# A change to a kernel

A Trainium2 kernel in Tile. Each change is traced through the code before it is run; then its result is given, and at the end why.

## The inputs

From the reference program:

~~~python
D_MODEL = 1024
BATCH = 1
SEQ = 1024
DEPTH = 1
DEC_BATCH = 8
DEC_SEQ = 4
PAST_LEN = 256
PAGE_SIZE = 128
SB_HEADS = 8
SB_HEAD_DIM = D_MODEL // 16
SB_DIM = SB_HEADS * SB_HEAD_DIM
SB_Q_BLOCK = 128
SB_BIAS_LO = -7.0
SB_BIAS_HI = -5.0
GDN_HEADS = 4
GDN_HEAD_DIM = D_MODEL // 8
GDN_DIM = GDN_HEADS * GDN_HEAD_DIM
CONV_WIDTH = 4
CONV_DIM = 3 * GDN_DIM
GDN_CHUNK = 64
D_FF = 4 * D_MODEL
NORM_EPS = 1e-6
L2_EPS = 1e-6
IN_SPLITS = (SB_DIM, SB_DIM, SB_DIM, CONV_DIM, GDN_DIM, GDN_HEADS, GDN_HEADS, D_MODEL, D_MODEL)
IN_DIM = sum(IN_SPLITS)
kernel_name = "stickbreak_gdn_parallel_hybrid_step"
F32 = jnp.float32
~~~

The reference program's inputs, by name, type and shape:

~~~text
x_prompt: float32 [1, 1024, 1024]
x_sample: float32 [8, 4, 1024]
cache_k: float32 [1, 20, 128, 8, 64]
cache_v: float32 [1, 20, 128, 8, 64]
page_table: int32 [8, 2]
state_conv: float32 [1, 8, 3, 1536]
state_ssm: float32 [1, 8, 4, 128, 128]
norm_mix_w: float32 [1, 1024]
w_in: float32 [1, 1024, 5640]
sb_bias: float32 [1, 8]
conv_w: float32 [1, 4, 1536]
a_log: float32 [1, 4]
dt_bias: float32 [1, 4]
gdn_norm_w: float32 [1, 128]
w_pa: float32 [1, 512, 1024]
w_pb: float32 [1, 512, 1024]
w_o: float32 [1, 1024, 1024]
norm_mlp_w: float32 [1, 1024]
w_up: float32 [1, 1024, 4096]
w_down: float32 [1, 4096, 1024]
norm_final_w: float32 [1024]
~~~

## The kernel

This version passes the check below. Parts that the changes do not touch are left out, as marked.

~~~python
# ... lines 1 to 4 stand in the diff
from concourse.masks import make_identity
from concourse._compat import with_exitstack
F32 = mybir.dt.float32
F32R = mybir.dt.float32r
I32 = mybir.dt.int32
I64 = mybir.dt.int64
AF = mybir.ActivationFunctionType
ALU = mybir.AluOpType
AX = mybir.AxisListType
PSUM = bass.MemoryType.PSUM
DRAM = bass.MemoryType.DRAM
P = 128
D = 1024
NP = 1024
NS = 32
T = NP + NS
# ... lines 21 to 24 left out
KT = D // P
FF = 4096
# ... lines 27 to 29 left out
NC = NP // P
EPS = 1e-6
L2_EPS = 1e-6
@with_exitstack
def hybrid_step(ctx, tc, x_prompt, x_sample, cache_k, cache_v, page_table, state_conv, state_ssm,
                norm_mix_w, w_in, sb_bias, conv_w, a_log, dt_bias, gdn_norm_w, w_pa, w_pb, w_o,
                norm_mlp_w, w_up, w_down, norm_final_w,
                y_prompt, y_sample, nk_prompt, nv_prompt, nk_sample, nv_sample,
                ncv_prompt, ncv_sample, nss_prompt, nss_sample, dbg=None):
    nc = tc.nc
    V, S_, G, PE, SY = nc.vector, nc.scalar, nc.gpsimd, nc.tensor, nc.sync
    def pool(name, bufs=1, stack=ctx, side=None, space=None):
        kw = {} if space is None else {"space": space}
        if side is not None:
            kw["side"] = side
        return stack.enter_context(tc.tile_pool(name=name, bufs=bufs, reuse_waits="tile", **kw))
# ... lines 46 to 51 stand in the diff
    psd = pool("psd", 2, space=PSUM)
    psf = pool("psf", 2, space=PSUM)
    psg = pool("psg", 2, space=PSUM)
    pst = pool("pst", 2, space=PSUM)
    def stage(wp, name):
        return wp.tile([P, 8 * P + 16], F32, tag="wst", name=name, bufs=1)[:, 0:8 * P].rearrange("p (k c) -> p k c", k=8)
    def dtile(name, f=False):
        if f:
            return psf.tile([P, 512], F32, tag="f", name=name)
        return psd.tile([P, 512], F32, tag="d", name=name)
    def gtile(name):
        return psg.tile([P, 512], F32, tag="g", name=name)
    def ttile(name):
        return pst.tile([P, 512], F32, tag="t", name=name)
    gctx = ExitStack()
    uc = pool("uc", stack=gctx, side="right")
    gw = pool("gw", stack=gctx, side="right")
    sctx = ExitStack()
    sp = pool("sp", 2, stack=sctx, side="right")
# ... lines 71 to 75 left out
    nc.scalar.dma_start(vrow[64:65, :], gdn_norm_w)
    nc.scalar.dma_start(vrow[65:73, :], norm_final_w.rearrange("(k p) -> k p", p=P))
    winv = w_in[0].rearrange("(k p) n -> p k n", p=P)
    xns, w0s = [], []
    for t in range(9):
        xn = sp.tile([P, D], F32, tag="xn", name=f"xn{t}", bufs=7)
        n = P if t < 8 else NS
        SY.dma_start(xn[:n], x_prompt[0, t * P:(t + 1) * P, :] if t < 8 else x_sample.rearrange("s t d -> (s t) d"))
        xns.append(xn)
        if t == 1:
            SY.dma_start(nmb, norm_mix_w.to_broadcast([P, D]))
        if t in (1, 3, 5):
            wp = wpool if t == 1 else gw if t == 5 else sp
            st = stage(wp, f"ws_u0{t}")
            col = {1: 2048, 3: 1536, 5: 2560}[t]
            SY.dma_start(st, winv[:, :, col:col + P])
# ... lines 92 to 97 stand in the diff
    V.memset(powc[:, 0:1], -0.5)
    V.memset(powc[:, 1:2], 0.5)
    def tr(out, in_, k=P):
        return PE.transpose(out, in_, ident[:k, :k])
    def rpow(out, in_, which, n):
        G.tensor_tensor(out, in_, powc[: out.shape[0], which:which + 1].to_broadcast([out.shape[0], n]), op=ALU.pow)
    wq = [None]
    def load_w(src, name, wp=wpool, st=None):
        nk = 8 if st is not None else src.shape[1]
        if st is None:
            st = stage(wp, f"ws_{name}")
            stv = st if nk == 8 else st.rearrange("p a b -> p (a b)").rearrange("p (k c) -> p k c", k=nk)
            wq[0] = SY.dma_start(stv, src)
        hi = wp.tile([P, 8, P], F32R, tag="wh", name=f"wh_{name}")
        lo = wp.tile([P, 8, P], F32R, tag="wl", name=f"wl_{name}")
        with tc.high_priority():
            S_.activation(hi, st, AF.Copy)
            V.tensor_tensor(lo, st, hi.bitcast(F32), op=ALU.subtract)
# ... lines 116 to 125 left out
    def spill(name):
        if dbg is not None and name in dbg:
            return dbg[name]
        return dr.tile([KT, P, T], F32, name=name)
# ... lines 130 to 161 left out
    xctx = ExitStack()
    zctx = ExitStack()
    zp = pool("zp", stack=zctx)
    xp = pool("xp", stack=xctx)
# ... lines 166 to 169 left out
    fk = pool("fk", stack=xctx)
    w0 = []
    for t in range(9):
# ... lines 173 to 176 left out
        S_.activation(junk[:n], xn[:n], AF.Square, accum_out=sst_[:n, t:t + 1])
# ... lines 178 to 182 left out
        for hf in range(2):
# ... lines 184 to 189 left out
            S_.activation(xh_, pv[:, :, :n], AF.Copy)
            V.tensor_tensor(xlc[cc][:, hf * 4:hf * 4 + 4, co:co + n], pv[:, :, :n], xh_.bitcast(F32), op=ALU.subtract)
        if t in (1, 3, 5):
            w0.append(load_w(None, f"u0{t}", gw if t == 5 else wpool, w0s[t // 2]))
# ... lines 194 to 199 left out
    sctx.close()
    def proj(jobs, f=False, wp=wpool, ws=None):
        if ws is None:
            ws = [load_w(winv[:, :, col:col + P], name, wp) for col, name, _ in jobs]
        for c, (o, n) in enumerate(CX):
# ... lines 205 to 210 left out
    def fetch_w(col):
        ahead_w[col] = stage(wpool, f"ws_c{col}")
        SY.dma_start(ahead_w[col], winv[:, :, col:col + P])
    def proj_steps(col, name, evac, done, next_col=None):
        ws = []
        def step(c, o, n):
            if not ws:
                if col not in ahead_w:
                    fetch_w(col)
                ws.append(load_w(None, name, st=ahead_w[col]))
# ... lines 221 to 229 left out
        return [lambda c=c, o=o, n=n: step(c, o, n) for c, (o, n) in enumerate(CX)]
    gk = pool("gk", stack=gctx, side="right")
# ... lines 232 to 237 left out
    G.affine_select(triu, triu, pattern=[[1, P]], compare_op=ALU.is_ge, fill=0.0, base=0, channel_multiplier=-1)
# ... lines 239 to 259 left out
        S_.activation(ax, ax, AF.Exp, scale=-1.0)
        S_.activation(ax, ax, AF.Ln, bias=1.0)
# ... lines 262 to 265 left out
    def decays():
# ... lines 267 to 273 left out
        V.tensor_tensor(wab[:, :, 32:40], wabr, wab[:, :, 0:8].bitcast(F32), op=ALU.subtract)
        for c, (o, n) in enumerate(CX):
# ... lines 276 to 304 left out
        V.tensor_tensor(egcf, eglf, cgf, op=ALU.subtract)
# ... lines 306 to 311 left out
        SY.dma_start(cg_d.rearrange("h c p -> c h p"), cgT)
    def conv_job(i, name):
        up = uc.tile([P, NP + 3], F32, tag="up", name=f"up{name}", bufs=2)
        V.memset(up[:, 0:3], 0.0)
        cv = uc.tile([P, NP + 8], F32, tag="cv", name=f"cv{name}", bufs=3)[:, 0:NP]
        def evac(c, o, n, pt):
            if c < 3:
                S_.activation(up[:, 3 + o:3 + o + n], pt[:, :n], AF.Copy)
                return
            m = NP - o
            S_.activation(up[:, 3 + o:3 + NP], pt[:, :m], AF.Copy)
            V.tensor_copy(us[:, i, :, 3:7], pt[:, m:n].rearrange("p (s t) -> p s t", s=8))
            V.tensor_scalar(cv, up[:, 0:NP], cwv(0, i), None, op0=ALU.mult)
            for j in range(1, 4):
                V.scalar_tensor_tensor(cv, up[:, j:j + NP], cwv(j, i), cv, op0=ALU.mult, op1=ALU.add)
            G.tensor_copy(cvs[:, i, 24:27], up[:, NP:NP + 3])
# ... lines 328 to 334 stand in the diff
                S_.activation(z, z, AF.Silu)
                G.tensor_copy(zs[:, h, :], z[:, NP:T])
                SY.dma_start(z_d[h], z[:, 0:NP])
        return 3072 + h * P, f"z{h}", evac
    def tr8(src, name, mk=ttile):
        ts_ = []
        for hf in range(2):
            pt = mk(f"t8_{name}_{hf}")
            for c in range(4):
                tr(pt[:, c * P:(c + 1) * P], src[:, (hf * 4 + c) * P:(hf * 4 + c + 1) * P])
            ts_.append(pt)
        return ts_
    def c8(ap):
        return ap.rearrange("p (c f) -> p c f", f=P)
    def gdn_head(h):
        (jk, kT), (jq, qT), (jv, vT) = conv_job(4 + h, f"k{h}"), conv_job(h, f"q{h}"), conv_job(8 + h, f"v{h}")
# ... lines 351 to 360 left out
        for i, (src, tag) in enumerate(((kT, "ms"), (qT, "tv"))):
            sq = gk.tile([P, NP], F32, tag=tag, name=f"sq{i}{h}")
            S_.activation(sq, src, AF.Square)
# ... lines 364 to 373 left out
        for a in range(4):
            rs = slice(32 * a, 32 * a + 32)
# ... lines 376 to 383 left out
        s1 = gk.tile([P, NC], F32, tag="s1", name=f"s1{h}", bufs=2)
        s2 = gk.tile([P, NC], F32, tag="s2", name=f"s2{h}", bufs=2)
        s3 = gk.tile([P, NC], F32, tag="s3", name=f"s3{h}", bufs=2)
        V.tensor_tensor(s1, rk, beta[:, :, h], op=ALU.mult)
# ... lines 388 to 393 left out
        for c in range(NC):
            sl = slice(c * P, (c + 1) * P)
            S_.activation(E1[:, sl], E1[:, sl], AF.Abs, bias=ncg[:, c, h:h + 1])
        S_.activation(E1, E1, AF.Exp, scale=-1.0)
        G.affine_select(c8(E2), c8(E1), pattern=[[0, NC], [1, P]], compare_op=ALU.is_ge, fill=0.0, base=0,
                        channel_multiplier=-1)
        G.affine_select(c8(E1), c8(E1), pattern=[[0, NC], [-1, P]], compare_op=ALU.is_gt, fill=0.0, base=0,
                        channel_multiplier=1)
        for c0 in range(0, NC, 2):
            pt = ttile(f"kk{h}_{c0}")
            for c in (c0, c0 + 1):
                sl = slice(c * P, (c + 1) * P)
# ... lines 406 to 408 left out
            for c in (c0, c0 + 1):
                sl = slice(c * P, (c + 1) * P)
# ... lines 411 to 414 left out
        for hf, pt in enumerate(tr8(kT, f"k{h}")):
            S_.activation(kn[:, hf * 512:(hf + 1) * 512], pt, AF.Copy)
# ... lines 417 to 423 left out
        G.memset(tv, 0.0)
        G.affine_select(tv, tv, pattern=[[1, 32], [-1, 32]], compare_op=ALU.not_equal, fill=1.0, base=0,
                        channel_multiplier=0)
        for k in range(31):
# ... lines 428 to 432 left out
            V.tensor_tensor(tv[:, k + 1:32, 0:k + 1], tv[:, k + 1:32, 0:k + 1], o3, op=ALU.subtract)
        SY.dma_start(tv_d[h].rearrange("b c i j -> (b c) (i j)"), tv.rearrange("s i j -> s (i j)"))
        t32 = gk.tile([P, NP], F32, tag="t32", name=f"t32{h}")
        G.memset(t32, 0.0)
# ... lines 437 to 440 left out
        for hf, pt in enumerate(tr8(vT, f"v{h}")):
            V.tensor_tensor(c8(vb[:, hf * 512:(hf + 1) * 512]), c8(pt),
                            s1[:, hf * 4:hf * 4 + 4].unsqueeze(2).to_broadcast([P, 4, P]), op=ALU.mult)
# ... lines 444 to 446 left out
        V.tensor_tensor(qe, qT, qe, op=ALU.mult)
# ... lines 448 to 450 left out
        cs_ = [slice(c * P, (c + 1) * P) for c in range(NC)]
        xf = gk.tile([P, NC, 32], F32, tag="tv", name=f"xf{h}")
        p1, p2 = gtile(f"l1{h}").rearrange("p (c f) -> p c f", f=64), gtile(f"l2{h}").rearrange("p (c f) -> p c f", f=64)
        halves = [(slice(64 * a, 64 * a + 32), slice(64 * a + 32, 64 * a + 64)) for a in range(2)]
# ... lines 455 to 457 left out
        for ra, rb in halves:
            S_.activation(xf[ra], p1[ra, :, 0:32], AF.Copy)
# ... lines 460 to 477 left out
        for r in range(2):
            S_.activation(every(x2, r), both(p3, r), AF.Copy)
# ... lines 480 to 483 left out
        for hf in range(2):
            hs = slice(hf * 512, (hf + 1) * 512)
            p5 = gtile(f"wt{h}_{hf}")
            for i in range(4):
                c = hf * 4 + i
                kb = gk.tile([P, P], F32, tag="kb", name=f"kb{h}_{c}", bufs=2)
                V.tensor_scalar(kb, kn[:, cs_[c]], s3[:, c:c + 1], None, op0=ALU.mult)
                PE.matmul(p5[:, i * P:(i + 1) * P], lhsT=kb, rhs=U[:, cs_[c]], start=True, stop=True)
            S_.activation(nw[:, hs], p5, AF.Copy, scale=-1.0)
# ... lines 493 to 495 left out
        for c in range(NC):
            sl = slice(c * P, (c + 1) * P)
# ... lines 498 to 504 left out
            S_.activation(yv, p6[:, 0:P], AF.Copy)
# ... lines 506 to 516 left out
            S_.activation(on[:, sl], p7[:, 0:P], AF.Copy)
            S_.activation(jk_, p7[:, 0:P], AF.Square, accum_out=f_[:, c:c + 1])
# ... lines 519 to 522 left out
        V.tensor_tensor(f_, f_, rq2, op=ALU.mult)
        V.tensor_scalar(f_, f_, 1.0 / P, EPS, op0=ALU.mult, op1=ALU.add)
        V.reciprocal(f_, f_)
        V.tensor_tensor(f_, f_, rq2, op=ALU.mult)
        rpow(f_, f_, 1, NC)
        for c in range(NC):
            sl = slice(c * P, (c + 1) * P)
            V.tensor_scalar(on[:, sl], on[:, sl], f_[:, c:c + 1], None, op0=ALU.mult)
        for hf, pt in enumerate(tr8(on, f"o{h}", gtile)):
            sl = slice(hf * 512, hf * 512 + 512)
# ... lines 533 to 536 left out
    gctx.close()
    bctx = ExitStack()
    bk = pool("bk", stack=bctx, side="right")
# ... lines 540 to 542 left out
    G.iota(rowi, pattern=[[0, 16]], base=0, channel_multiplier=1)
    V.tensor_scalar(idx, idx, P, None, op0=ALU.mult)
    V.tensor_tensor(idx, idx, rowi, op=ALU.add)
# ... lines 546 to 548 left out
    def keys(s):
        kg = bk.tile([P, 2, 512], F32, tag="kg", name=f"kg{s}", bufs=2)
        for pg in range(2):
            G.indirect_dma_start(kg[:, pg, :], None, ckf, bass.IndirectOffsetOnAxis(ap=idx[:, 2 * s + pg:2 * s + pg + 1], axis=0))
        kt = bk.tile([P, 4, 260], F32, tag="kts", name=f"kts{s}", bufs=4)
        for p2 in range(2):
# ... lines 555 to 558 left out
            S_.activation(kt[:, 2 * p2:2 * p2 + 2, 0:256], pt.rearrange("p (a f) -> p a f", a=2), AF.Copy)
        kts_[s] = kt
    def values(s):
        vgs[s] = bk.tile([P, 2, 512], F32, tag="vg", name=f"vg{s}", bufs=4)
        for pg in range(2):
            G.indirect_dma_start(vgs[s][:, pg, :], None, cvf, bass.IndirectOffsetOnAxis(ap=idxv[:, 2 * s + pg:2 * s + pg + 1], axis=0))
# ... lines 565 to 567 left out
    def values_at(mark, ss):
        with tc.issue_after(mark.ins):
# ... lines 570 to 572 left out
    dctx = ExitStack()
    dk = pool("dk", stack=dctx, side="right")
    blkf = blk.rearrange("p b t -> p (b t)")
    V.memset(blk, 1.0)
    G.affine_select(blk, blk, pattern=[[-4, 32], [0, 4]], compare_op=ALU.is_ge, fill=0.0, base=0, channel_multiplier=1)
    G.affine_select(blk, blk, pattern=[[4, 32], [0, 4]], compare_op=ALU.is_ge, fill=0.0, base=3, channel_multiplier=-1)
    G.affine_select(ublk, blkf, pattern=[[1, P]], compare_op=ALU.is_ge, fill=0.0, base=0, channel_multiplier=-1)
    G.affine_select(lblk, blkf, pattern=[[-1, P]], compare_op=ALU.is_gt, fill=0.0, base=0, channel_multiplier=1)
# ... lines 581 to 583 left out
    G.affine_select(ms8, ms8, pattern=[[1, NSEQ], [-1, NSEQ], [0, 4]], compare_op=ALU.not_equal, fill=1.0, base=0,
# ... lines 585 to 598 left out
    G.tensor_copy(cvs[:, :, 0:24].rearrange("p i (s j) -> p i s j", s=8), us[:, :, :, 4:7])
    for b in range(3):
# ... lines 601 to 604 left out
        S_.activation(cvo, pt[0:27, :], AF.Copy)
        bs = slice(b * 512, (b + 1) * 512)
# ... lines 607 to 612 left out
    for i, src in enumerate((qd, kd, vd)):
        tr(ptn[:, i * P:(i + 1) * P], src)
    qkv = dk.tile([P, 3 * P], F32, name="dqkv")
    S_.activation(qkv, ptn[:, 0:3 * P], AF.Copy)
# ... lines 617 to 620 left out
    V.tensor_reduce(dss, sq2, axis=AX.X, op=ALU.add)
    V.tensor_scalar(dss, dss, L2_EPS, None, op0=ALU.add)
# ... lines 623 to 635 left out
    V.tensor_scalar(gb, ones, dg_, None, op0=ALU.mult)
# ... lines 637 to 646 left out
    V.tensor_scalar(dE, pcd[:, 0:P], dcg[:, 0:1], None, op0=ALU.subtract)
    S_.activation(dE, dE, AF.Abs)
    S_.activation(dE, dE, AF.Exp, scale=-1.0)
    dE1 = dk.tile([P, P], F32, name="dE1")
    V.tensor_tensor(dE1, dE, lblk, op=ALU.mult)
    V.tensor_tensor(dE, dE, ublk, op=ALU.mult)
# ... lines 653 to 655 left out
    V.tensor_tensor(degc, dcg[:, 1:2], dcg[:, 0:1], op=ALU.subtract)
# ... lines 657 to 660 left out
    V.tensor_tensor(ds1, drk, db_, op=ALU.mult)
    V.tensor_tensor(ds2, drk2, db_, op=ALU.mult)
# ... lines 663 to 675 left out
    for i, i0 in enumerate((4, 0)):
# ... lines 677 to 689 left out
    for it in range(3):
        py = gtile(f"dy{it}")
        PE.matmul(py[:, 0:P], lhsT=dMT, rhs=dy, start=True, stop=True)
        dy = dk.tile([P, P], F32, tag="dyt", name=f"dyt{it}", bufs=2)
        mark = V.tensor_tensor(dy, dr_, py[:, 0:P], op=ALU.subtract)
# ... lines 695 to 702 left out
    S_.activation(dj, don, AF.Square, accum_out=df)
    V.tensor_tensor(df, df, drq2, op=ALU.mult)
    V.tensor_scalar(df, df, 1.0 / P, EPS, op0=ALU.mult, op1=ALU.add)
    V.reciprocal(df, df)
    V.tensor_tensor(df, df, drq2, op=ALU.mult)
    rpow(df, df, 1, 1)
    V.tensor_scalar(don, don, df, None, op0=ALU.mult)
# ... lines 710 to 714 left out
    SY.dma_start(o_d[4:8, :, NP:T].rearrange("h p c -> p h c"), dot)
    dkp = dk.tile([P, P], F32, name="dkp")
    V.tensor_scalar(dkp, knd, degc, None, op0=ALU.mult)
# ... lines 718 to 723 left out
    for hf in range(2):
        pts = [(gtile if h % 2 == 0 else ttile)(f"dst{h}{hf}") for h in range(GH)]
        for h in range(GH):
            hs = slice(32 * h, 32 * h + 32)
            PE.matmul(pts[h], lhsT=dkp[hs, :], rhs=vexp[hs, 4 * hf:4 * hf + 4, :].rearrange("p s v -> p (s v)"),
# ... lines 729 to 733 left out
    dctx.close()
# ... lines 735 to 737 left out
    for p in range(4):
        for nm, col, keep_s in (("q", 0, qsT), ("k", 512, ksT), ("v", 1024, vsT)):
            hi = lo = f = None
            if nm != "q":
                f = fk.tile([P, T], F32, tag="ft", name=f"{nm}f{p}", bufs=NFT)
# ... lines 743 to 746 left out
            def ev(c, o, n, pt, f=f, hi=hi, lo=lo, keep_s=keep_s[:, p, :]):
                m = min(n, NP - o)
                with tc.high_priority():
                    if hi is not None:
                        S_.activation(hi[:, o:o + m], pt[:, :m], AF.Copy)
                    if lo is not None:
                        V.tensor_tensor(lo[:, o:o + m], pt[:, :m], hi[:, o:o + m].bitcast(F32), op=ALU.subtract)
                    if f is not None:
                        S_.activation(f[:, o:o + m], pt[:, :m], AF.Copy)
# ... lines 756 to 758 left out
            if nm != "q":
                nt = fk.tile([P, NP], F32, tag="ft", name=f"nt{nm}{p}", bufs=NFT)
                for hf, pt in enumerate(tr8(f, f"n{nm}{p}", lambda n_: dtile(n_, True))):
                    S_.activation(nt[:, hf * 512:(hf + 1) * 512], pt, AF.Copy)
# ... lines 763 to 766 left out
            if nm == "k":
                lo = f[:, 0:NP]
                V.tensor_tensor(lo, lo, hi.bitcast(F32), op=ALU.subtract)
            if nm != "v":
                for dst, src in zip(q_d if nm == "q" else k_d, (hi.bitcast(F32), lo)):
                    SY.dma_start(dst[p], src)
    brow = bk.tile([P, 1], F32, name="brow")
    t48 = bk.tile([P, 8], F32, name="t48")
    V.tensor_tensor(t48, sbb, m84, op=ALU.mult)
    V.tensor_reduce(brow, t48, axis=AX.X, op=ALU.add)
# ... lines 777 to 785 left out
    V.tensor_tensor(sel, sgrp.unsqueeze(2).to_broadcast([P, 4, 4]), m4.unsqueeze(1).to_broadcast([P, 4, 4]), op=ALU.mult)
    pns = [ttile("pks_n"), ttile("pvs_n")]
    nats = []
    for nm, srcT, pt, dst in (("k", ksT, pns[0], nk_sample), ("v", vsT, pns[1], nv_sample)):
# ... lines 790 to 792 left out
        S_.activation(t_, pt[0:NS, :], AF.Copy)
        SY.dma_start(dst[0].rearrange("s t h d -> (s t) (h d)"), t_)
        nats.append(t_)
# ... lines 796 to 803 left out
    def fetch_head(p, rs, tiles):
        for r in range(2):
            for tl, src in zip(tiles, (q_d[r], k_d[0], k_d[1])):
                SY.dma_start(tl[64 * r:64 * r + 64].bitcast(F32), src[p, rs])
        return tiles
    head0 = fetch_head(0, slice(0, 64), [zp.tile([P, NP], F32R, tag="zz", name="qs0")]
                       + [fk.tile([P, NP], F32R, tag="ft", name=f"{nm}0", bufs=NFT) for nm in ("kh", "kl")])
    for g in range(2):
# ... lines 812 to 834 left out
        V.tensor_tensor(ds_, ds_, dp, op=ALU.mult)
# ... lines 836 to 844 left out
        S_.activation(dw.rearrange("p a b -> p (a b)"), pw[:, 0:2 * P], AF.Copy)
        dwn = bk.tile([32, P], F32, tag="dwn", name=f"dwn{g}")
        S_.activation(dwn, pw[0:32, 2 * P:3 * P], AF.Copy)
        pav = ttile(f"dav{g}")
        for pg in range(3):
            for s4 in range(4):
                rs = slice(32 * s4, 32 * s4 + 32)
# ... lines 852 to 862 left out
    SY.dma_start(o_d[0:4, :, NP:T].rearrange("h p c -> p h c"), osT)
    bctx.close()
    actx = ExitStack()
    ak = pool("ak", 2, stack=actx, side="right")
    LAG = 4
    def attn_load(hh):
        p, a = hh // 2, hh % 2
        rs = slice(64 * a, 64 * a + 64)
        return fetch_head(p, rs, [ak.tile([P, NP], F32R, tag=nm, name=f"{nm}{hh}") for nm in ("qs", "kh", "kl")])
    def scores(blk):
# ... lines 873 to 875 left out
        qsl = slice(i * P, n)
# ... lines 877 to 883 left out
        G.affine_select(s[:, qsl], s[:, qsl], pattern=[[-1, P]], compare_op=ALU.is_gt, fill=0.0, base=0,
                        channel_multiplier=1)
        am = ak.tile([P, NP], F32, tag="am", name=f"am{hh}_{i}", bufs=2)
        G.tensor_scalar(am[:, :n], s[:, :n], -1.0, 1.0, op0=ALU.mult, op1=ALU.add)
# ... lines 888 to 892 left out
    def transposed(blk, s):
        hh, i = blk
        wt = ak.tile([P, NP], F32, tag="wt", name=f"wt{hh}_{i}", bufs=3)
        for b0 in range(0, i + 1, 4):
# ... lines 897 to 900 left out
            S_.activation(wt[:, b0 * P:(b0 + bn) * P], pt[:, :bn * P], AF.Copy)
# ... lines 902 to 907 left out
    def values_of(blk):
# ... lines 909 to 911 left out
        if hh < 6:
# ... lines 913 to 917 left out
            rs = slice(64 * a, 64 * a + 64)
# ... lines 919 to 925 left out
            S_.activation(oTs[hh][:, m, :], po[:, 0:P], AF.Copy)
# ... lines 927 to 934 left out
        for b in range(i + 1):
            for x in range(2):
                rs = slice(64 * x, 64 * x + 64)
                PE.matmul(po[rs, 0:P], lhsT=vn[:, b, rs], rhs=wts[6 + x, i][:, b * P:(b + 1) * P], start=(b == 0), stop=(b == i))
        cs_ = slice(i * P, (i + 1) * P)
        S_.activation(oah3[:, cs_], po[:, 0:P], AF.Copy)
        V.tensor_tensor(oal3[:, cs_], po[:, 0:P], oah3[:, cs_].bitcast(F32), op=ALU.subtract)
# ... lines 942 to 948 left out
        hh, _ = blks[x]
# ... lines 950 to 954 left out
    def stage_b(x, fill):
        ahead = state[min(x + LAG, NB - 1)][1]
        with tc.issue_after(ahead.ins):
            wts[blks[x]], last = transposed(blks[x], state[x][0])
        if x:
            with tc.issue_after(last.ins):
# ... lines 961 to 972 left out
    def gate_steps(j, b):
        gt = fk.tile([P, T], F32, tag="ft", name=f"gt{b}_{j}", bufs=NFT)
# ... lines 975 to 1003 left out
    for x, (j, b) in enumerate(gjobs[11:]):
        for c in range(len(CX)):
            fills.append(lambda j=j, b=b, c=c: gate_step(j, b, c))
            t = 4 * x + c
            if t % 2 == 1 and t >= 3:
                fills.append(lambda t=(t - 3) // 2: residual_step(t))
    pipeline(0, SPLIT, fills)
    ofb0 = zp.tile([P, 4, 256], F32, tag="zz", name="ofb0")
    SY.dma_start(ofb0, o_d[4:8, :, 0:256].rearrange("k p c -> p k c"))
    xctx.close()
    tbctx = ExitStack()
    oa3 = pool("oa3", stack=tbctx)
    oah3 = oa3.tile([P, T], F32R, name="oah3")
    oal3 = oa3.tile([P, T], F32R, name="oal3")
    tbp = pool("tbp", stack=tbctx)
    z2p = pool("z2p", stack=tbctx)
    ofs = oa3.tile([P, NS], F32, name="ofs")
    SY.dma_start(ofs, o_d[3, :, NP:T])
    S_.activation(oah3[:, NP:T], ofs, AF.Copy)
    V.tensor_tensor(oal3[:, NP:T], ofs, oah3[:, NP:T].bitcast(F32), op=ALU.subtract)
    wpav = w_pa[0].rearrange("(k p) n -> p k n", p=P)
    wpbv = w_pb[0].rearrange("(k p) n -> p k n", p=P)
    def dense4(pt, w_, jj, xh_, xl_, n):
        cs_ = slice(jj * P, (jj + 1) * P)
        dense(pt, [w_[0][:, k, cs_] for k in range(4)], [w_[1][:, k, cs_] for k in range(4)], xh_, xl_, n)
# ... lines 1029 to 1034 stand in the diff
        obl[c] = obp.tile([P, 4, CX[c][1]], F32R, name=f"obl{c}")
    for c in range(len(CX)):
        ob_tiles(c)
    for c, (o, n) in enumerate(CX):
        if c == 0:
            st = ofb0
        else:
            if c == 1:
                st = z2p.tile([P, 4, 288], F32, tag="zz", name="ofb1")[:, :, 0:256]
            elif c == 2:
                st = obp.tile([P, 4, 256], F32, name="ofb2")
            else:
                st = z2p.tile([P, 4, 288], F32, tag="zz", name="ofb3")
            mark = SY.dma_start(st, o_d[4:8, :, o:o + n].rearrange("k p c -> p k c"))
        with tc.high_priority():
            S_.activation(obh[c], st, AF.Copy)
            V.tensor_tensor(obl[c], st, obh[c].bitcast(F32), op=ALU.subtract)
# ... lines 1052 to 1055 left out
    def pb_step(j, c, first):
# ... lines 1057 to 1060 left out
        if jp and first:
            with tc.issue_after(mark.ins), tc.issue_after(wq[0].ins):
# ... lines 1063 to 1068 left out
    steps = [lambda j=j, c=c, f=(x == 0): pb_step(j, c, f) for j in range(KT) for x, c in enumerate(range(4))]
# ... lines 1070 to 1072 left out
    for k in range(2):
        st = zp.tile([P, T], F32, tag="zz", name="ofa0") if k == 0 else z2p.tile([P, 4 * 288], F32, tag="zz", name="ofa1")[:, 0:T]
        SY.dma_start(st, o_d[k])
        ofa.append(st)
    obctx.close()
    actx.close()
    oactx = ExitStack()
    oap = pool("oap", stack=oactx)
    woctx = ExitStack()
    wop = pool("wop", 2, stack=woctx, side="right")
    def pad(tp_, words, name):
        G.memset(tp_.tile([P, words], F32, name=name, bufs=1), 0.0)
    pad(wop, 16, "wgap")
    mctx = ExitStack()
    mp = pool("mp", stack=mctx, side="right")
    gaps = ExitStack()
    gap = pool("gap", 2, stack=gaps, side="right")
    oA = [None] * 3 + [(oah3, oal3)]
    for k in range(3):
        oh = oap.tile([P, T], F32R, name=f"oah{k}")
        ol = oap.tile([P, T], F32R, name=f"oal{k}")
        if k == 2:
            st = oap.tile([P, T], F32, name="ofa2")
# ... lines 1096 to 1098 left out
        S_.activation(oh, st, AF.Copy)
        V.tensor_tensor(ol, st, oh.bitcast(F32), op=ALU.subtract)
        oA[k] = (oh, ol)
    HN = T // 2
    QG, GO, HP, MP = (256, 272), (0, 256), 576, 544
    CQ = [(h, g, h * HN + GO[g], QG[g]) for h in range(2) for g in range(2)]
    ks = (3, 0, 1, 2)
    ms_ = []
    for jp in range(4):
        wa = load_w(wpav[:, :, jp * 256:(jp + 1) * 256], f"pa{jp}")
        for jj in range(2):
# ... lines 1110 to 1112 left out
            ga = gap.tile([P, T], F32, tag="ga", name=f"ga{j}")
            SY.dma_start(ga, gA_d[j])
            for c, (h, g, o, n) in reversed(list(enumerate(CQ))):
                pt = dtile(f"pa{j}_{c}", f=(c % 2 == 1))
                cs_ = slice(jj * P, (jj + 1) * P)
                dense(pt, [wa[0][:, k, cs_] for k in ks], [wa[1][:, k, cs_] for k in ks],
                      [oA[k][0][:, o:o + n] for k in ks], [oA[k][1][:, o:o + n] for k in ks], n)
                g_ = ga[:, o:o + n]
                V.tensor_tensor(g_, pt[:, :n], g_, op=ALU.mult)
                V.tensor_tensor(g_, g_, tbs[j][:, o:o + n], op=ALU.add)
                mo = mh[:, h, GO[g]:GO[g] + n]
                S_.activation(mo, g_, AF.Copy)
                V.tensor_tensor(ml_[:, h, GO[g]:GO[g] + n], g_, mo.bitcast(F32), op=ALU.subtract)
            ms_.append((mh, ml_))
    gaps.close()
    oactx.close()
    tbctx.close()
# ... lines 1130 to 1135 stand in the diff
    xg = [None, None]
    xg[0] = pool("xg0", stack=xg_ctx[0])
    kxctx = ExitStack()
    xkp = pool("xkp", 3, stack=kxctx)
    tctx = ExitStack()
    tp = pool("tp", 2, stack=tctx, side="right")
    wov = w_o[0].rearrange("(k p) n -> p k n", p=P)
    wuv = w_up[0].rearrange("(k p) n -> p k n", p=P)
    wdv = w_down[0].rearrange("(k p) n -> p k n", p=P)
    h_d = dr.tile([FF // P, P, T], F32, name="h_d")
    NPU, NPL = 3, 2
    hc_d = dr.tile([FF // P // 2 - NPL, 7, P, HN], F32, name="hc_d")
    def by_group(ap, g):
        return ap.rearrange("p (h n) -> p h n", h=2)[:, :, GO[g]:GO[g] + QG[g]]
    def split(src, hi, lo):
        S_.activation(hi, src, AF.Copy)
        V.tensor_tensor(lo, src, hi.bitcast(F32), op=ALU.subtract)
    def load_8(src, name):
        wh = wop.tile([P, 8, P], F32R, tag="wh", name=f"wh_{name}")
        wl = wop.tile([P, 8, P], F32R, tag="wl", name=f"wl_{name}")
        for q in range(2):
            qs_ = slice(4 * q, 4 * q + 4)
            st = wop.tile([P, 4, P], F32, tag="wst", name=f"ws_{name}{q}")
            SY.dma_start(st, src[:, qs_, :])
# ... lines 1160 to 1164 left out
    def out_proj(g):
        n = QG[g]
        gs = slice(GO[g], GO[g] + n)
        sqa[g] = nrm.tile([P, 2, n], F32, tag="sqa", name=f"sqa{g}")
        for j in range(KT):
            wh, wl = load_8(wov[:, :, j * P:(j + 1) * P], f"wo{g}{j}")
            xr = tp.tile([P, 2, n], F32, tag="xr", name=f"xr{g}{j}", bufs=3)
            SY.dma_start(xr, by_group(xT_d[j], g))
# ... lines 1173 to 1177 left out
            SY.dma_start(by_group(x1_d[j], g), xr)
# ... lines 1179 to 1181 left out
            S_.activation(xks[g, kk][:, q, r], xr, AF.Copy, scale=mlw[:, j:j + 1])
            if j == 0:
                S_.activation(sqa[g], xr, AF.Square)
            else:
                sq = tp.tile([P, 2, n], F32, tag="sq", name=f"sq{g}{j}")
                S_.activation(sq, xr, AF.Square)
                V.tensor_tensor(sqa[g], sqa[g], sq, op=ALU.add)
    Xh, Xl = [[None] * 8, [None] * 8], [[None] * 8, [None] * 8]
    def blocks(g):
        for i in range(8 - g):
            Xh[g][i] = xg[g].tile([P, 4, (256, 288)[g]], F32R, name=f"Xh{g}{i}")[:, :, 0:QG[g]]
            Xl[g][i] = xg[g].tile([P, 4, (256, 288)[g]], F32R, name=f"Xl{g}{i}")[:, :, 0:QG[g]]
    def norm(g):
        n = QG[g]
# ... lines 1196 to 1202 left out
        with tc.high_priority():
            V.tensor_scalar(rs2[:TN], pss[:TN, 0:8], 1.0 / D, EPS, op0=ALU.mult, op1=ALU.add)
            rpow(rs2[:TN], rs2[:TN], 0, 8)
            for h in range(2):
# ... lines 1207 to 1211 left out
                S_.activation(R2[:, h], prb[:, :n], AF.Copy)
        for kk in range(2):
# ... lines 1214 to 1219 left out
            def put(i, src):
                ks_ = slice(2 * kk, 2 * kk + 2)
                split(src, Xh[g][i][:, ks_], Xl[g][i][:, ks_])
# ... lines 1223 to 1227 left out
            V.tensor_tensor(x11, x12, x11, op=ALU.subtract)
            V.tensor_tensor(x12, x22, x12, op=ALU.subtract)
            V.tensor_tensor(x22, x22, x11, op=ALU.subtract)
            V.tensor_tensor(x21, x22, x21, op=ALU.subtract)
            put(2, x22)
            put(3, x12)
            put(4, x11)
            put(5, x21)
    NF = FF // P // 2
    mk4 = [lambda n_: dtile(n_), lambda n_: dtile(n_, True), gtile, ttile]
    bank = [0]
    def next_bank(name):
        bank[0] += 1
        return mk4[bank[0] % 4](name)
    def combos(f, g, t):
        V.tensor_tensor(t[:, 4], t[:, 3], t[:, 0], op=ALU.subtract)
        V.tensor_tensor(t[:, 3], t[:, 6], t[:, 3], op=ALU.subtract)
# ... lines 1245 to 1252 stand in the diff
        rows = (t[:, 0:4:3], t[:, 1:7:5])
        for r in range(2):
            wh, wl = load_8(wuv[:, :, (f + NF * r) * P:(f + NF * r + 1) * P], f"up{f}{r}")
            for h, (i, ii) in enumerate(((0, 1), (7, 6))):
                pt = next_bank(f"pu{f}{g}{r}_{h}")
                dense(pt, wh, wl, [Xh[g][i][:, k] for k in range(4)] + [Xh[g][ii][:, k] for k in range(4)],
                      [Xl[g][i][:, k] for k in range(4)] + [Xl[g][ii][:, k] for k in range(4)], n)
                S_.activation(rows[r][:, h], pt[:, :n], AF.Relu)
            S_.activation(rows[r], rows[r], AF.Square)
            if f < NPL:
                SY.dma_start(by_group(h_d[f + NF * r], g), rows[r])
        if f >= NPL:
            combos(f, g, t)
    def up_weights(f):
        a = wop.tile([P, 8, P], F32, tag="wh", name=f"ua{f}")
        b = wop.tile([P, 8, P], F32, tag="wl", name=f"ub{f}")
        SY.dma_start(a, wuv[:, :, f * P:(f + 1) * P])
        SY.dma_start(b, wuv[:, :, (f + NF) * P:(f + NF + 1) * P])
        s1 = u7b.tile([P, 4, P], F32, tag="us1", name=f"us1{f}")
        out = []
        def put(src):
# ... lines 1274 to 1277 left out
            split(src, hi, lo)
            out.append(([hi[:, k] for k in range(4)], [lo[:, k] for k in range(4)]))
        a11, a12, a21, a22 = a[:, 0:4], a[:, 4:8], b[:, 0:4], b[:, 4:8]
        put(a11)
        put(a12)
        V.tensor_tensor(s1, a21, a22, op=ALU.add)
        V.tensor_tensor(a21, a11, a21, op=ALU.subtract)
        V.tensor_tensor(a11, s1, a11, op=ALU.subtract)
        put(a11)
        put(a21)
        put(s1)
        put(a22)
        V.tensor_tensor(a12, a12, a11, op=ALU.subtract)
        put(a12)
        return out
    def up_products(w7, f, g):
        pts = []
        n = QG[g]
        for i in range(7):
            pt = next_bank(f"pu{f}{g}_{i}")
            dense(pt, w7[i][0], w7[i][1], [Xh[g][i][:, k] for k in range(4)], [Xl[g][i][:, k] for k in range(4)], n)
            pts.append(pt[:, :n])
        p1, p2, p6, p7, p5, p4, p3 = pts
        t = seven(f"t{f}{g}", g)
        u1, u2 = t[:, 2], t[:, 5]
        S_.activation(u1, p1, AF.Copy)
        with tc.high_priority():
            V.tensor_tensor(t[:, 0], p2, u1, op=ALU.add)
            V.tensor_tensor(u1, p6, u1, op=ALU.add)
            V.tensor_tensor(u2, p7, u1, op=ALU.add)
            V.tensor_tensor(u1, p5, u1, op=ALU.add)
# ... lines 1309 to 1322 stand in the diff
    norm(0)
    out_proj(1)
    tctx.close()
    mctx.close()
# ... lines 1327 to 1333 stand in the diff
    for f in range(NPU):
        up_plain(f, 0)
    kxctx.close()
    u7a = pool("u7a", stack=uctx)
    pad(u7a, 16, "agap")
# ... lines 1339 to 1345 stand in the diff
    xg_ctx[1].close()
    woctx.close()
    xg_ctx[0].close()
    nctx.close()
    fctx, mxctx, rwctx = ExitStack(), ExitStack(), ExitStack()
    h2 = pool("h2", 12, stack=fctx)
    w2 = pool("w2", 8, stack=fctx)
    pad(w2, 16, "w2gap")
    fp = pool("fp", stack=fctx)
    acp = pool("acp", stack=mxctx)
    rw = pool("rw", 5, stack=rwctx, side="right")
    wdf = w_down[0].rearrange("(f p) n -> f p n", p=P)
    HJ = KT // 2
    HD2 = D // 2
    hq = [None]
    def split2(tl):
        S_.activation(tl[:, 0], tl[:, 1].bitcast(F32), AF.Copy)
        V.tensor_tensor(tl[:, 1], tl[:, 1].bitcast(F32), tl[:, 0].bitcast(F32), op=ALU.subtract)
    def load_h(src, name, eng=SY):
        tl = h2.tile([P, 2, HP], F32R, tag="h", name=name)[:, :, 0:HN]
        hq[0] = eng.dma_start(tl[:, 1].bitcast(F32), src)
        split2(tl)
        return tl
    PARTS = {"a11": (0, 0), "a12": (1, 0), "a21": (0, 1), "a22": (1, 1)}
    def load_part(q, f, nm, eng=SY):
        r, c = PARTS[nm]
        return eng.dma_start(q[nm], wdf[f + NF * r, :, c * HD2:(c + 1) * HD2])
    def quarters(f):
# ... lines 1374 to 1389 stand in the diff
        return ap[:, h * HN:(h + 1) * HN]
    def targets(i, j):
        if i == 1:
            return half(ys[j], 0)
        if i == 6:
            return half(ys[j], 1)
        if i == 5:
            return half(ys[j + HJ], 0)
        return acc[i, j]
    def combine(i, j):
        def add(out, x):
            V.tensor_tensor(out, out, x, op=ALU.add)
        if i == 1:
            add(half(ys[j], 0), acc[0, j])
        elif i == 2:
            add(acc[2, j], acc[0, j])
        elif i == 3:
            add(acc[3, j], acc[2, j])
            add(half(ys[j + HJ], 0), acc[3, j])
            add(half(ys[j + HJ], 1), acc[3, j])
        elif i == 4:
            add(half(ys[j + HJ], 1), acc[4, j])
            add(acc[2, j], acc[4, j])
            add(half(ys[j], 1), acc[2, j])
    YLOAD = {1: (0, 0), 3: (HJ, 0), 4: (0, 1), 6: (HJ, 1)}
    last_q = [None]
    def queued(load, keep_=True):
        with ExitStack() as st:
            if last_q[0] is not None:
                st.enter_context(tc.issue_after(last_q[0].ins))
            r = load()
        if keep_:
            last_q[0] = r if hasattr(r, "ins") else hq[0]
        return r
    groups = [list(range(2, 6)), list(range(6, 11)), list(range(11, 16))]
    for gi, fs in enumerate(groups):
        qs2 = [quarters(f) for f in fs]
        if gi:
            for q, f in zip(qs2, fs):
                for nm in PARTS:
                    queued(lambda: load_part(q, f, nm), False)
        for i in range(7):
            hs, ws = [None] * len(fs), [None] * len(fs)
            for n, (q, f) in enumerate(zip(qs2, fs)):
                if gi == 0 and i < 3:
                    for nm in (("a11",), ("a12",), ("a21", "a22"))[i]:
                        if i == 0:
                            load_part(q, f, nm, G)
                        else:
# ... lines 1439 to 1459 stand in the diff
                    dst = targets(i, j)[:, ns_]
                    with tc.high_priority():
                        if gi == 0 and i in (0, 2, 3, 4):
                            S_.activation(dst, pt[:, :n], AF.Copy)
                        elif i == 5:
# ... lines 1465 to 1472 stand in the diff
    lp = pool("lp", 3, stack=fctx)
    fl = list(range(NPL)) + list(range(NF, NF + NPL))
    wd = [wlp.tile([P, 2, D], F32R, name=f"wd{f}") for f in fl]
    hid = [[], []]
    for c in range(2):
        for i, f in enumerate(fl):
            cs_ = slice(c * HD2, (c + 1) * HD2)
            st = wlp.tile([P, HD2], F32, tag="wst", name=f"wds{f}_{c}", bufs=3)
            SY.dma_start(st, wdf[f, :, cs_])
            S_.activation(wd[i][:, 0, cs_], st, AF.Copy)
            V.tensor_tensor(wd[i][:, 1, cs_], st, wd[i][:, 0, cs_].bitcast(F32), op=ALU.subtract)
            if c == 0:
                hid[0].append(load_h(half(h_d[f], 0), f"hp{f}_0"))
    pad(wlp, 8, "wlgap")
    hid[1] = [load_h(half(h_d[f], 1), f"hp{f}_1") for f in fl]
    sa = lp.tile([P, T], F32, name="sa", bufs=1)
    sl = lp.tile([P, T], F32, name="sl", bufs=1)
    stages = [[0, 1], [2, 3], [4, 5], [6, 7, 8]]
    bk2 = [lambda n_: dtile(n_), lambda n_: dtile(n_, True)]
    for c, tiles in enumerate(stages):
        _, g, o, q = CQ[c]
        o2 = GO[g]
        for j in range(KT):
            cs_ = slice(j * P, (j + 1) * P)
            pt = bk2[j % 2](f"pv{c}_{j}")
            hs = hid[c // 2]
            dense(pt, [w[:, 0, cs_] for w in wd], [w[:, 1, cs_] for w in wd], [h[:, 0, o2:o2 + q] for h in hs],
                  [h[:, 1, o2:o2 + q] for h in hs], q)
# ... lines 1501 to 1503 left out
            if j == 0:
                S_.activation(sa[:, o:o + q], yv_, AF.Square)
            else:
                sb_ = lp.tile([P, q], F32, tag="sb", name=f"sb{c}_{j}") if j < KT - 1 else sl[:, o:o + q]
                S_.activation(sb_, yv_, AF.Square)
                if j < KT - 1:
                    V.tensor_tensor(sa[:, o:o + q], sa[:, o:o + q], sb_, op=ALU.add)
            S_.activation(yv_, yv_, AF.Copy, scale=vec[:, 65 + j:66 + j])
        with tc.high_priority():
# ... lines 1513 to 1516 left out
            for i, t in enumerate(tiles):
                n = P if t < 8 else NS
                PE.matmul(pf[:n, i:i + 1], lhsT=sa[:, t * P:t * P + n], rhs=ones[:, 0:1], start=True, stop=False)
                PE.matmul(pf[:n, i:i + 1], lhsT=sl[:, t * P:t * P + n], rhs=ones[:, 0:1], start=False, stop=True)
            V.tensor_scalar(fr[:, 0:2], pf[:, 0:2], 1.0 / D, EPS, op0=ALU.mult, op1=ALU.add)
            if m == 3:
                V.tensor_scalar(fr[:NS, 2:3], pf[:NS, 2:3], 1.0 / D, EPS, op0=ALU.mult, op1=ALU.add)
            rpow(fr, fr, 0, 3)
        for i, t in enumerate(tiles):
            n = P if t < 8 else NS
            fo = lp.tile([P, D], F32, tag="fo", name=f"fo{t}")
            for hf in range(2):
                pt = (gtile, ttile)[hf](f"fin{t}_{hf}") if i < 2 else dtile(f"fin{t}_{hf}", hf == 1)
                for j in range(4):
                    tr(pt[:n, j * P:(j + 1) * P], ys[4 * hf + j][:, t * P:t * P + n])
                if hf == 0:
                    S_.activation(fo[:n, 0:512], pt[:n], AF.Copy, scale=fr[:n, i:i + 1])
                else:
# ... lines 1535 to 1540 stand in the diff
_OUTS = [(1, 1024, 1024), (8, 4, 1024), (1, 1, 8, 128, 8, 64), (1, 1, 8, 128, 8, 64), (1, 8, 4, 8, 64), (1, 8, 4, 8, 64),
         (1, 1, 3, 1536), (1, 8, 3, 1536), (1, 1, 4, 128, 128), (1, 8, 4, 128, 128)]
def kernel(**inputs):
    import numpy as _np
    import concourse.bacc as _bacc
    from concourse.bass_utils import run_bass_kernel_spmd as _run
    nc = _bacc.Bacc("TRN2", target_bir_lowering=False, num_devices=1)
    arrays, args = {}, []
    for name in _INS:
        a = _np.ascontiguousarray(inputs[name])
        arrays[f"in_{name}_dram"] = a
        args.append(nc.dram_tensor(f"in_{name}_dram", a.shape, mybir.dt.from_np(a.dtype), kind="ExternalInput").ap())
    for i, shape in enumerate(_OUTS):
        args.append(nc.dram_tensor(f"out_{i}_dram", shape, F32, kind="ExternalOutput").ap())
    with tile.TileContext(nc, schedule_with_timeline_sim=True) as tc:
        hybrid_step(tc, *args)
    r = _run(nc, [arrays], core_ids=[0])
    return tuple(r.results[0][f"out_{i}_dram"] for i in range(len(_OUTS)))
~~~

## The check

Each version is built for the chip and then run in the instruction-level simulator with its race detector on. The run must end, and the outputs must be finite and agree with the reference within bounds. A version can fail by a data race, a semaphore race, a deadlock, NaN or inf, wrong values, a read of memory that it has not written, or a refusal by the build. The simulator fills memory that was never written with NaN and refuses most reads of bytes that still belong to an earlier tile. Tile gives a tile its slot at its first write; tiles of one tag take their slots in the order in which the code first writes them, while other ready work may be reordered; a deadlock over slots is found when the kernel is built.

## Change 1, to the kernel above

~~~diff
--- before.py
+++ after.py
@@ -1,4 +1,4 @@
-from contextlib import ExitStack
+from contextlib import ExitStack, contextmanager, nullcontext
 import concourse.bass as bass
 import concourse.tile as tile
 from concourse import mybir
@@ -46,6 +46,7 @@
     cst = pool("cst")
     wctx = ExitStack()
     wpool = pool("wpool", 2, stack=wctx)
+    wpad = wpool.tile([P, 32], F32, name="wpad", bufs=1)
     kctx = ExitStack()
     keep = pool("keep", stack=kctx)
     dr = ctx.enter_context(tc.tile_pool(name="dr", bufs=1, space=DRAM))
@@ -92,6 +93,7 @@
             w0s.append(st)
     ident = cst.tile([P, P], F32, name="ident")
     make_identity(nc, ident)
+    V.memset(wpad, 0.0)
     ones = cst.tile([P, P], F32, name="ones")
     V.memset(ones, 1.0)
     powc = cst.tile([P, 2], F32, name="powc")
@@ -328,7 +330,7 @@
             S_.activation(cv, cv, AF.Silu)
         return (1536 + i * P, f"u{name}", evac), cv
     def z_job(h):
-        z = zp.tile([P, T + 48], F32, tag="zz", name=f"z{h}")[:, 0:T]
+        z = zp.tile([P, T + 16], F32, tag="zz", name=f"z{h}")[:, 0:T]
         def evac(c, o, n, pt):
             S_.activation(z[:, o:o + n], pt[:, :n], AF.Copy)
             if c == 3:
@@ -1029,6 +1031,7 @@
     tbs = [tbp.tile([P, T], F32, name=f"tb{j}") for j in range(KT)]
     obctx = ExitStack()
     obp = pool("obp", stack=obctx)
+    V.memset(obp.tile([P, 32], F32, name="obpad"), 0.0)
     obh, obl = [None] * 4, [None] * 4
     def ob_tiles(c):
         obh[c] = obp.tile([P, 4, CX[c][1]], F32R, name=f"obh{c}")
@@ -1130,6 +1133,8 @@
     zctx.close()
     kctx.close()
     wctx.close()
+    tlctx = ExitStack()
+    tlp = pool("tlp", stack=tlctx)
     nctx = ExitStack()
     nrm = pool("nrm", stack=nctx)
     xg_ctx = [ExitStack(), ExitStack()]
@@ -1245,8 +1250,11 @@
         V.tensor_tensor(t[:, 2], t[:, 6], t[:, 4], op=ALU.subtract)
         V.tensor_tensor(t[:, 5], t[:, 2], t[:, 1], op=ALU.subtract)
         SY.dma_start(hc_d[f - NPL, :, :, GO[g]:GO[g] + QG[g]].rearrange("i p n -> p i n"), t)
+    sevens = [0]
     def seven(name, g):
-        return up_.tile([P, 7, QG[g]], F32, tag="t", name=name)
+        sevens[0] += 1
+        return (up_, tlp)[sevens[0] % 2 == 0].tile([P, 7 * QG[1] + 8], F32, tag="t", name=name)[:, 0:7 * QG[g]].rearrange(
+            "p (i n) -> p i n", i=7)
     def up_plain(f, g):
         t = seven(f"tp{f}{g}", g)
         n = QG[g]
@@ -1309,14 +1317,18 @@
             V.tensor_tensor(t[:, 6], p5, u2, op=ALU.add)
             V.tensor_tensor(t[:, 1], u2, p4, op=ALU.subtract)
             V.tensor_tensor(t[:, 3], p3, u1, op=ALU.add)
-        rows = (t[:, 0:4:3], t[:, 1:7:5])
-        for r in range(2):
-            S_.activation(rows[r], rows[r], AF.Relu)
-            S_.activation(rows[r], rows[r], AF.Square)
-            if f < NPL:
-                SY.dma_start(by_group(h_d[f + NF * r], g), rows[r])
-        if f >= NPL:
-            combos(f, g, t)
+        def tail():
+            rows = (t[:, 0:4:3], t[:, 1:7:5])
+            for r in range(2):
+                S_.activation(rows[r], rows[r], AF.Relu)
+                S_.activation(rows[r], rows[r], AF.Square)
+                if f < NPL:
+                    SY.dma_start(by_group(h_d[f + NF * r], g), rows[r])
+            if f >= NPL:
+                combos(f, g, t)
+        if (f, g) == (NF - 1, 1):
+            return tail
+        tail()
     out_proj(0)
     pad(wop, 40, "wtop")
     blocks(0)
@@ -1327,7 +1339,7 @@
     uctx = ExitStack()
     xg[1] = pool("xg1", stack=xg_ctx[1], side="right")
     blocks(1)
-    up_ = pool("up_", 2, stack=uctx, side="right")
+    up_ = pool("up_", stack=uctx, side="right")
     pad(up_, 16, "ugap")
     u7b = pool("u7b", stack=uctx, side="right")
     norm(1)
@@ -1339,7 +1351,7 @@
     for f in range(NPU, NF):
         w7 = up_weights(f)
         for g in range(2):
-            up_products(w7, f, g)
+            last_rows = up_products(w7, f, g)
         if f < 2 * NPU:
             up_products(up_weights(f - NPU), f - NPU, 1)
     uctx.close()
@@ -1374,16 +1386,21 @@
         return {nm: rw.tile([P, HD2], F32, tag=nm, name=f"{nm}_{f}") for nm in ("a21", "s1", "a22", "a12", "a11")}
     def weight_part(q, f, i):
         if i == 2:
-            V.tensor_tensor(q["s1"], q["a21"], q["a22"], op=ALU.add)
-            V.tensor_tensor(q["a21"], q["a11"], q["a21"], op=ALU.subtract)
-            V.tensor_tensor(q["a11"], q["s1"], q["a11"], op=ALU.subtract)
+            G.tensor_tensor(q["s1"], q["a21"], q["a22"], op=ALU.add)
+            G.tensor_tensor(q["a21"], q["a11"], q["a21"], op=ALU.subtract)
+            G.tensor_tensor(q["a11"], q["s1"], q["a11"], op=ALU.subtract)
         elif i == 3:
-            V.tensor_tensor(q["a12"], q["a12"], q["a11"], op=ALU.subtract)
+            G.tensor_tensor(q["a12"], q["a12"], q["a11"], op=ALU.subtract)
         src = q[("a11", "a12", "a11", "a21", "s1", "a22", "a12")[i]]
         tl = w2.tile([P, 2, HD2], F32R, tag="w", name=f"w{f}_{i}")
-        S_.activation(tl[:, 0], src, AF.Copy)
-        V.tensor_tensor(tl[:, 1], src, tl[:, 0].bitcast(F32), op=ALU.subtract)
+        first_w.append((S_.activation(tl[:, 0], src, AF.Copy),
+                        V.tensor_tensor(tl[:, 1], src, tl[:, 0].bitcast(F32), op=ALU.subtract)))
         return tl
+    first_w = []
+    @contextmanager
+    def after_first():
+        with tc.issue_after(first_w[3][0].ins), tc.issue_after(first_w[3][1].ins):
+            yield
     ys = [None] * KT
     acc = {}
     def half(ap, h):
@@ -1439,21 +1456,26 @@
                             queued(lambda: load_part(q, f, nm))
             for n, f in enumerate(fs):
                 ld = lambda: load_h(hc_d[f - NPL, i], f"hc{f}_{i}", G if gi == 0 and i == 0 else SY)
-                hs[n] = queued(ld) if gi == 0 and i else ld()
+                with after_first() if (gi, i) == (0, 1) else nullcontext():
+                    hs[n] = queued(ld) if gi == 0 and i else ld()
             with tc.high_priority() if gi == i == 0 else ExitStack():
                 ws = [weight_part(q, f, i) for q, f in zip(qs2, fs)]
+            if gi == i == 0:
+                with after_first():
+                    last_rows()
             if gi == 0 and i == 0:
                 ys[:] = [fp.tile([P, T], F32, name=f"y{j}") for j in range(KT)]
             if gi == 0 and i in YLOAD:
                 j0, h = YLOAD[i]
                 for j in range(j0, j0 + HJ):
                     queued(lambda: SY.dma_start(half(ys[j], h), half(x1_d[j], h)))
-            for j in range(HJ):
-                if gi == 0 and i in (0, 2, 3, 4):
+            if gi == 0 and i in (0, 2, 3, 4):
+                for j in range(HJ):
                     acc[i, j] = acp.tile([P, HN], F32, name=f"acc{i}_{j}")
-                cs_ = slice(j * P, (j + 1) * P)
-                for g, n in enumerate(QG):
-                    ns_ = slice(GO[g], GO[g] + n)
+            for g, n in enumerate(QG):
+                ns_ = slice(GO[g], GO[g] + n)
+                for j in range(HJ):
+                    cs_ = slice(j * P, (j + 1) * P)
                     pt = next_bank(f"pw{gi}{i}_{j}{g}")
                     dense(pt, [w[:, 0, cs_] for w in ws], [w[:, 1, cs_] for w in ws], [h[:, 0, ns_] for h in hs],
                           [h[:, 1, ns_] for h in hs], n)
@@ -1465,8 +1487,8 @@
                             V.tensor_tensor(dst, dst, pt[:, :n], op=ALU.subtract)
                         else:
                             V.tensor_tensor(dst, pt[:, :n], dst, op=ALU.add)
-                if gi == len(groups) - 1:
-                    combine(i, j)
+                    if g and gi == len(groups) - 1:
+                        combine(i, j)
     mxctx.close()
     rwctx.close()
     wlp = pool("wlp", stack=fctx, side="right")
@@ -1535,6 +1557,7 @@
                     V.tensor_scalar(fo[:n, 512:1024], pt[:n], fr[:n, i:i + 1], None, op0=ALU.mult)
             SY.dma_start(y_prompt[0, t * P:t * P + P, :] if t < 8 else y_sample.rearrange("s t d -> (s t) d"), fo[:n])
     fctx.close()
+    tlctx.close()
 _INS = ['x_prompt', 'x_sample', 'cache_k', 'cache_v', 'page_table', 'state_conv', 'state_ssm', 'norm_mix_w', 'w_in',
         'sb_bias', 'conv_w', 'a_log', 'dt_bias', 'gdn_norm_w', 'w_pa', 'w_pb', 'w_o', 'norm_mlp_w', 'w_up', 'w_down',
         'norm_final_w']
~~~

### Trace

1. The diff, in order.
- Import: adds `contextmanager, nullcontext`.
- `wpad`: 32 words in `wpool`, filled by `V.memset(wpad, 0.0)`.
- `z_job`: tile T+48 becomes T+16, tag `zz`.
- `obpad`: 32 words in `obp`, memset at once.
- `tlctx`/`tlp`: a left pool opened before `nrm` and closed after `fctx`.
- `seven`: alternates `up_` and `tlp`, tag `t`, 7*272+8 words.
- `up_products`: its end becomes `tail()`, returned for (15, 1).
- `up_`: 2 bufs become 1.
- `last_rows = up_products(...)` in the loop.
- `weight_part`: four adds and subtracts move from V to G; pairs are appended to `first_w`.
- `after_first`: two `issue_after` contexts.
- Down loop: `hs` loads under `after_first`, `last_rows()` called, j/g loops swapped, `combine` moved under `if g`.

2. Pads. Does anything read `wpad` before it is written? No reader is printed, and the memset on V stands before any close of `wpool`. `obpad` is written in its own line. For `zz`, `z[:, 0:T]` needs 1056 of 1072 words, and `ofb0` needs 1024. These close.

3. Which pool holds the deferred tile? `up_plain` runs 3 times with g=0, so `sevens` is 1, 2, 3. The loop f=3..15 makes 26 calls, plus 3 for f=3,4,5, giving 32. Call 1 goes to `up_`, call 2 to `tlp`, call 31 (f=15, g=0) to `up_`, and call 32 (f=15, g=1) to `tlp`. Thus `uctx.close()` does not release the tile that `tail` still uses. Call 31 ran its own tail at once.

4. Is `last_rows` callable? The final g is 1 and f = NF-1 = 15, so `return tail` is the last assigned value; 15 < 6 is false, so no later call follows. `t`, `f`, `g` belong to that call's frame. `tail` works on `t` views and reads no PSUM: the seven products were consumed by the adds above it. This closes on lifetime.

5. Slots in a one-buffer pool: call 3 in `up_` needs tile 1 released, whose last accessor is the DMA out of `rows`; call 30 in `tlp` ran its tail inline before call 32. Each tile is finished in program order before the next of its tag, so no cycle. Shape: for g=0 the slice is 0:1792 and splits as 7 by 256; for g=1, 1904 splits as 7 by 272, inside 1912.

6. DRAM order: `combos(15, 1, t)` writes `hc_d[13, :, :, 256:528]`. Its reader is `hc_d[f - NPL, i]` with f=15, in groups[2], traced after `last_rows()` at gi=i=0. The first group reads rows 0 to 3. The write precedes the read in trace order, and Tile tracks the dependency.

7. `after_first` indices: the first call of `weight_part` at gi=i=0 runs for f=2,3,4,5, so `first_w` has 4 entries and `first_w[3]` exists when `last_rows()` runs. At (0, 1) it is entered before the new `weight_part` calls, still with 4 entries. At (0, 0) `nullcontext()` is used. Could the edges close a cycle? f=5's weight activation needs its `a11` load on G and the fourth of 8 `w` slots; neither needs `tail` or an i=1 hidden tile. At (0, 1), `hs` takes h slots 5 to 8 of 12. No cycle.

8. G operands: `q[...]` are F32 SBUF tiles of `rw`; GpSimd may not touch PSUM and none is there. At i=2 the chain `s1`, `a21`, `a11` is elementwise, same partitions. The cores keep their own 16 partitions, so the Trainium skill's warning about consecutive Pool instructions concerns other partitions. The `a11` overwrite follows the i=0 readers through Tile's dependencies.

9. Loop swap: `acc[i, j]` for all four j is now created before the g loop. `ns_` depends on g, `cs_` on j. `combine(i, j)` runs at g=1, gi=2, after both halves of that j. For i=1, j=0: `half(ys[0], 0)` has 0:256 from g=0 and 256:528 from g=1, then adds `acc[0, 0]`, finished at i=0. For i=4: `acc[2, j]` finished at i=2. The last trip, i=6, combines nothing. Values agree.

10. Space: does the longer life of `tlp` fit the down phase? In `seven`, 1912 words is 7648 bytes per partition. `up_` also falls to one slot, so the up phase is nearly level. After `uctx` closes, though, `tlp` remains while `up_` does not. Bytes per partition open together:
- `h2`: 12 slots × 2 × 576 × 4 = 55296.
- `w2`: 8 × 2 × 512 × 4 = 32768, plus the 64-byte pad.
- `fp`: 8 `y` tiles × 1056 × 4 = 33792.
- `acp`: i in (0, 2, 3, 4), 4 j each, 16 × 528 × 4 = 33792.
- `rw`: 5 tags × 5 bufs × 512 × 4 = 51200.

These come to 206912. `cst` adds `ident` 512 and `ones` 512: 207936.

11. Against the limit: the Trainium skill's page "SBUF — State Buffer" gives 224 KiB less 16 KiB of DMA-descriptor scratch, about 208 KiB, which is 212992 bytes. Before the change, 207936 leaves 5056 for the other constants. With `tlp`, 207936 + 7648 = 215584, which exceeds 212992 by 2592 bytes, before `vec` and the rest of `cst`.

12. Can one of these pools be absent then? `mxctx` and `rwctx` close only after the group loop; `h2`, `w2`, `fp` close with `fctx`; `tlctx.close()` is the last line. All `rw` buffers are used, since groups of 5 fill them. The `acc` tiles carry distinct names and stay live until gi=2. `rw` is on the right, the others on the left, and both sides share one partition space. Nothing in this diff shrinks a pool of this phase. The sum stands.

13. Weighing. Lifetime, order, indices and operand rules close. The space total exceeds the documented usable size by at least 2592 bytes, which would stop the build before anything runs. The uncertainty is that the page's figure is approximate. The forecast is a refusal for space. Should the allocator have more room, the riskiest access is the late read of `t`, closed by the 32nd call of `seven` landing in `tlp`.

Verdict before the run: the build refuses it (chance of passing: 40 in 100).

### Result

The version was refused by the build.

~~~text
ValueError: Not enough space for pool "rw" with 50 kb per partition, max_allocated=0 in MemoryType.SB. There was 46.5625 kb per partition left
  Pool allocated at kernel.py:45
  line 1579, in kernel: hybrid_step(tc, *args)
~~~

## Trying a fix

Steps 10 to 12 found this: `tlp` stays open while `rw` asks for 50 kb and 46.5625 kb remain. The 3520 missing bytes come out of the 7648 `tlp` adds; its slot, idle after `last_rows()`, can hold the eighth `y` tile, freeing 4224 in `fp`.

~~~diff
--- before.py
+++ after.py
@@ -1465,5 +1465,6 @@
                     last_rows()
             if gi == 0 and i == 0:
-                ys[:] = [fp.tile([P, T], F32, name=f"y{j}") for j in range(KT)]
+                ys[:] = [fp.tile([P, T], F32, name=f"y{j}") for j in range(KT - 1)]
+                ys[KT - 1:] = [tlp.tile([P, 7 * QG[1] + 8], F32, tag="t", name=f"y{KT - 1}")[:, 0:T]]
             if gi == 0 and i in YLOAD:
                 j0, h = YLOAD[i]
~~~

`fp` falls by 4224 bytes, so about 51904 stand against the 51200 of `rw`, 704 to spare. `y7` takes 1056 of 1912 words, is first written at i=3 and waits for the output DMA of `tail`, which needs nothing later. `tlp` outlives `fp`, so the life suffices. The risks are a changed schedule or a second fault that the refusal hid, such as in the down phase's new edges; a pass is more likely. Chance of passing: 77 in 100.

The patched version passed the check.

The pass confirms that `rw` now finds its space and that reusing the `tlp` slot for `y7` brings no deadlock, race or wrong value in the simulator; the patched version was not run on a chip. It cures the shortage and keeps every line of the change. It gives up some freedom of order: the first load into `y7`, at i=3, must wait for the output DMA of `tail`. Two of the 2112-byte `acc` tiles would also fit in the slot as one tile and free 4224 bytes in `acp`; this was not tried. All four tiles of one `i` would not fit, since they take 2112 words and the slot has 1912.

## Why change 1 failed

The deciding rule comes from the message: a pool must fit in what the pools still open leave. Before the change both `t` buffers lived in `up_`, which `uctx.close()` had released by the time `rw` was placed. The remainder would then have been 55328 bytes, 4128 more than `rw` needs, and that protected the passing kernel.

The build refuses this version, so no program exists and nothing reaches a chip.

The trace in hindsight. The forecast was right. Steps 10 to 12 decided it: the phase was added up in bytes and the longer life of `tlp` was seen. The printed pools give 215584, which is 2592 over 212992. The message's shortfall is 928 larger, likely for the most part the constants in `cst` that step 11 left uncounted in "before `vec` and the rest of `cst`". The result settles the outcome that step 13 left in doubt, but the message gives only the space left and not the total, so it does not confirm the page's approximate figure. The refused build did not test the slots, order and values in steps 2 to 9. The patched version keeps the lines they discuss, and its pass agrees with their conclusions without testing each one alone.

To carry over. When a change moves a buffer into a pool that outlives its old one, add up in bytes every pool open in each later phase it now spans, not only the phase in which it is used.
